# Eight-expert MLP: two matmuls with biases and ReLU between

A Trainium2 kernel in Tile, and a series of changes to it. Each change is traced through the code, then its result is given.

For each of eight experts the kernel transposes `x` on TensorE, forms `hT` from `w1` with a ScalarE ReLU and bias, and multiplies `hT` by `w2` into PSUM accumulators seeded with `b2`. The loop over `s` runs `first_product(s)` for `s` below 8 and, from trip 3 on, `second_product(s - LAG)`. The weights, `b2` and experts 2 to 7 of `x` are loaded and cast to fp16 by DMAs on the gpsimd queue, kept in program order by `ordered`. The list `ring` gives each such load but those of expert 0's `w1` and of `b2`, and each output `flush` of experts 0 to 6, the trip at which it may be issued. Every tile tag has a fixed number of slots, and a new tile waits until all accesses of the tile that held its slot are done.

## The reference

~~~python
import numpy as np
def setup_inputs():
    n_experts, capacity, hidden, expert_hidden = 8, 256, 512, 2048
    return {
        "x": np.random.randn(n_experts, capacity, hidden).astype(np.float32),
        "w1": np.random.randn(n_experts, hidden, expert_hidden).astype(np.float32),
        "w2": np.random.randn(n_experts, expert_hidden, hidden).astype(np.float32),
        "b1": np.random.randn(n_experts, expert_hidden).astype(np.float32),
        "b2": np.random.randn(n_experts, hidden).astype(np.float32),
    }
def reference(x: np.ndarray, w1: np.ndarray, w2: np.ndarray,
              b1: np.ndarray, b2: np.ndarray) -> np.ndarray:
    h = np.matmul(x, w1) + b1[:, np.newaxis, :]
    h = np.maximum(h, 0)
    return (np.matmul(h, w2) + b2[:, np.newaxis, :]).astype(np.float32)
import numpy as _np_drawn
_drawn = setup_inputs
def setup_inputs():
    _np_drawn.random.seed(5911908)
    return _drawn()
~~~

## The kernel

This version passes the check below.

~~~python
from contextlib import ExitStack
import concourse.bass as bass
import concourse.tile as tile
from concourse import bass_utils, mybir
from concourse.masks import make_identity
from concourse._compat import with_exitstack
@with_exitstack
def kernel_body(
    ctx: ExitStack,
    tc: tile.TileContext,
    x: bass.AP,
    w1: bass.AP,
    w2: bass.AP,
    b1: bass.AP,
    b2: bass.AP,
    out: bass.AP,
):
    nc = tc.nc
    fp32 = mybir.dt.float32
    fp16 = mybir.dt.float16
    E, T, H = x.shape
    M = w1.shape[2]
    P = 128
    nTB = T // P
    nKC = H // P
    nJ = M // P
    HL = 320
    LAG = 3
    LATE = (5, 6)
    RING = (0, 1, 2, 3, 4) + LATE
    PARTS = {}
    nXF32 = 2
    def ordered(ins):
        return tc.keep_in_program_order(ins)
    singles = ctx.enter_context(tc.tile_pool(name="singles", bufs=1))
    w1_pool = ctx.enter_context(tc.tile_pool(name="w1", bufs=3))
    w2_pool = ctx.enter_context(tc.tile_pool(name="w2", bufs=3))
    w2t_pool = ctx.enter_context(tc.tile_pool(name="w2t", bufs=1))
    x_pool = ctx.enter_context(tc.tile_pool(name="xp", bufs=4))
    xT_pool = ctx.enter_context(tc.tile_pool(name="xTp", bufs=2))
    hT_pool = ctx.enter_context(tc.tile_pool(name="hT", bufs=LAG + 2))
    out_pool = ctx.enter_context(tc.tile_pool(name="outp", bufs=3))
    psum_x = ctx.enter_context(tc.tile_pool(name="psum_x", bufs=1, space=bass.MemoryType.PSUM))
    psum_h = ctx.enter_context(tc.tile_pool(name="psum_h", bufs=3, space=bass.MemoryType.PSUM))
    psum_o = ctx.enter_context(tc.tile_pool(name="psum_o", bufs=2, space=bass.MemoryType.PSUM))
    ident = singles.tile([P, P], fp32)
    ident16 = singles.tile([P, P], fp16)
    ones1 = singles.tile([1, P], fp16)
    b2_sb = singles.tile([1, E * H], fp16)
    b1_rows = singles.tile([E * 2, M // 2], fp32)
    b1T = singles.tile([P, nJ, E], fp32)
    x16 = [None] * E
    xT = [None] * E
    w1_sb = [None] * E
    w2_sb = [None] * E
    hT = [None] * E
    pending = {}
    def load_x(e):
        x16[e] = x_pool.tile([P, nTB, H], fp16, tag="x16", name="x16")
        ordered(nc.gpsimd.dma_start(
            out=x16[e], in_=x[e].rearrange("(p tb) h -> p tb h", tb=nTB)
        ))
    def load_w1(e):
        w1_sb[e] = w1_pool.tile([P, nKC, M], fp16, tag="w1", name="w1sb")
        ordered(nc.gpsimd.dma_start(
            out=w1_sb[e], in_=w1[e].rearrange("(p kc) m -> p kc m", kc=nKC)
        ))
    def load_w2(e):
        src = w2[e].rearrange("(p j) h -> p j h", j=nJ)
        w2_sb[e] = []
        t = w2_pool.tile([P, nJ, H], fp16, tag="w2", name="w2sb")
        step = nJ if e < E - 2 else nJ // 2
        for lo in range(0, nJ, step):
            ordered(nc.gpsimd.dma_start(out=t[:, lo : lo + step, :], in_=src[:, lo : lo + step, :]))
            w2_sb[e].append((lo, lo + step, 0, H, t[:, lo : lo + step, :]))
    def load_w2_piece(e, lo, hi, c0, c1):
        t = w2t_pool.tile([P, hi - lo, c1 - c0], fp16, tag=f"w2_{lo}_{c0}", name=f"w2_{lo}_{c0}")
        src = w2[e].rearrange("(p j) h -> p j h", j=nJ)
        ordered(nc.gpsimd.dma_start(out=t, in_=src[:, lo:hi, c0:c1]))
        if w2_sb[e] is None:
            w2_sb[e] = []
        w2_sb[e].append((lo, hi, c0, c1, t))
    def transposes(e):
        pt = psum_x.tile([P, nKC, T], fp16, tag="psx", name="psx")
        for kc in range(nKC):
            for tb in range(nTB):
                ordered(nc.tensor.transpose(
                    out=pt[:, kc, tb * P : (tb + 1) * P],
                    in_=x16[e][:, tb, :].rearrange("p (q kc) -> p q kc", kc=nKC)[:, :, kc],
                    identity=ident16,
                ))
        xT[e] = xT_pool.tile([P, nKC, T], fp16, tag="xT", name="xT")
        nc.vector.tensor_copy(out=xT[e], in_=pt)
    def first_product(e):
        hT[e] = hT_pool.tile([P, nJ, T], fp16, tag="hT", name="hT")
        for j in range(nJ):
            ph = psum_h.tile([P, T], fp32, tag="ph", name="ph")
            for kc in range(nKC):
                ordered(nc.tensor.matmul(
                    out=ph,
                    lhsT=w1_sb[e][:, kc, :].rearrange("p (q j) -> p q j", j=nJ)[:, :, j],
                    rhs=xT[e][:, kc, :],
                    start=(kc == 0),
                    stop=(kc == nKC - 1),
                ))
            nc.scalar.activation(
                out=hT[e][:, j, :],
                in_=ph,
                func=mybir.ActivationFunctionType.Relu,
                bias=b1T[:, j, e : e + 1],
                scale=1.0,
            )
            if j == nJ // 2 and e + 1 < E:
                transposes(e + 1)
    def flush(e):
        dst, src = pending.pop(e)
        ordered(nc.gpsimd.dma_start(out=dst, in_=src))
    def store(e, po, c0, c1, split):
        w = c1 - c0
        pool = out_pool if w == H else singles
        out_sb = pool.tile([P, nTB, w], fp32, tag=f"out{c0}_{w}", name=f"out{w}")
        nc.vector.tensor_copy(out=out_sb[:, 0, :], in_=po[0])
        nc.scalar.copy(out=out_sb[:, 1, :], in_=po[1])
        dst = out[e].rearrange("(p tb) h -> p tb h", tb=nTB)[:, :, c0:c1]
        if split and c1 == H:
            nc.sync.dma_start(out=dst[:, 0, :], in_=out_sb[:, 0, :])
            nc.scalar.dma_start(out=dst[:, 1, :], in_=out_sb[:, 1, :])
        elif e in RING:
            pending[e] = (dst, out_sb)
        else:
            step = P // PARTS.get(e, 1)
            for lo in range(0, P, step):
                nc.sync.dma_start(out=dst[lo : lo + step], in_=out_sb[lo : lo + step])
    def second_product(e):
        if e < E - 1:
            blocks = [(0, H, psum_o, "po")]
        else:
            blocks = [(0, HL, psum_o, "po"), (HL, H, psum_h, "ph")]
        acc = {}
        for c0, c1, pool, tag in blocks:
            for tb in range(nTB):
                t = pool.tile(
                    [P, c1 - c0], fp32, tag=tag if tag == "ph" else f"{tag}{tb}", name=f"acc{tb}"
                )
                acc[c0, tb] = t
                ordered(nc.tensor.matmul(
                    out=t,
                    lhsT=ones1,
                    rhs=b2_sb[0:1, e * H + c0 : e * H + c1],
                    start=True,
                    stop=False,
                ))
        for lo, hi, p0, p1, t in w2_sb[e]:
            mine = [b for b in blocks if p0 <= b[0] and b[1] <= p1]
            for tb in range(nTB):
                for j in range(lo, hi):
                    for c0, c1, _, _ in mine:
                        ordered(nc.tensor.matmul(
                            out=acc[c0, tb],
                            lhsT=hT[e][:, j, tb * P : (tb + 1) * P],
                            rhs=t[:, j - lo, c0 - p0 : c1 - p0],
                            start=False,
                            stop=(j == nJ - 1),
                        ))
            if hi == nJ:
                for c0, c1, _, _ in mine:
                    store(e, [acc[c0, tb] for tb in range(nTB)], c0, c1, e == E - 1)
    x32 = singles.tile([P, nXF32, nTB, H], fp32)
    for e in range(nXF32):
        (nc.sync if e == 0 else nc.scalar).dma_start(out=x32[:, e], max_dma_last_dim=2048, in_=x[e].rearrange("(p tb) h -> p tb h", tb=nTB))
    nc.scalar.dma_start(out=b1_rows, in_=b1.rearrange("e (s i) -> (e s) i", s=2))
    load_w1(0)
    ordered(nc.gpsimd.dma_start(
        out=b2_sb,
        in_=b2.rearrange("e h -> (e h)").rearrange("(o f) -> o f", o=1),
    ))
    make_identity(nc, ident)
    make_identity(nc, ident16)
    nc.vector.memset(ones1, 1.0)
    for e in range(nXF32):
        x16[e] = x_pool.tile([P, nTB, H], fp16, tag="x16", name="x16")
        nc.vector.tensor_copy(out=x16[e], in_=x32[:, e])
    pb = psum_x.tile([P, nJ, E, 2], fp32, tag="psx", name="pb")
    for j in range(nJ):
        for s in range(2):
            ordered(nc.tensor.matmul(
                out=pb[s * 64 : (s + 1) * 64, j, :, :],
                lhsT=b1_rows.rearrange("r (q j) -> r q j", j=nJ)[:, :, j],
                rhs=ident[0 : 2 * E, 0 : 2 * E],
                start=True,
                stop=True,
            ))
    for s in range(2):
        nc.vector.tensor_copy(
            out=b1T[s * 64 : (s + 1) * 64, :, :], in_=pb[s * 64 : (s + 1) * 64, :, :, s]
        )
    transposes(0)
    ring = []
    for s in range(1, E + LAG - 1):
        if s < E:
            if s >= nXF32:
                ring.append((s - 2, load_x, (s,)))
            ring.append((s - 2, load_w1, (s,)))
        if s >= LAG:
            ring.append((s - 2, load_w2, (s - LAG,)))
        if s >= 2 * LAG:
            ring.append((s - 2, flush, (s - 2 * LAG,)))
    e = E - LAG - 1
    for piece in (
        (0, 4, 0, H), (4, 7, 0, H), (7, 10, 0, H), (10, 12, 0, H),
        (12, 14, 0, HL), (14, 16, 0, HL), (12, 14, HL, H), (14, 16, HL, H),
    ):
        ring.append((0, load_w2_piece, (E - 1,) + piece))
        if e in RING and e not in LATE:
            ring.append((e + LAG + 1, flush, (e,)))
            e += 1
    for e in LATE:
        ring.append((e + LAG + 1, flush, (e,)))
    for s in range(E + LAG):
        while ring and ring[0][0] <= s:
            _, put, args = ring.pop(0)
            put(*args)
        if s < E:
            first_product(s)
        if s >= LAG:
            second_product(s - LAG)
    assert not ring and not pending
_INS = ['x', 'w1', 'w2', 'b1', 'b2']
_OUTS = [((8, 256, 512), 'float32')]
def kernel(**inputs):
    import numpy as _np
    import concourse.bacc as _bacc
    import concourse.tile as _tile
    from concourse import mybir as _mybir
    from concourse.bass_utils import run_bass_kernel_spmd as _run
    nc = _bacc.Bacc("TRN2", target_bir_lowering=False, num_devices=1)
    arrays, args = {}, []
    for name in _INS:
        a = _np.ascontiguousarray(inputs[name])
        if a.dtype.kind in "iu":
            a = a.astype(_np.int64)
        arrays[f"in_{name}_dram"] = a
        args.append(nc.dram_tensor(f"in_{name}_dram", a.shape, _mybir.dt.from_np(a.dtype), kind="ExternalInput").ap())
    for i, (shape, dtype) in enumerate(_OUTS):
        dt = _mybir.dt.from_np(_np.dtype(dtype))
        args.append(nc.dram_tensor(f"out_{i}_dram", shape, dt, kind="ExternalOutput").ap())
    with _tile.TileContext(nc) as tc:
        kernel_body(tc, *args)
    r = _run(nc, [arrays], core_ids=[0])
    got = tuple(r.results[0][f"out_{i}_dram"] for i in range(len(_OUTS)))
    return got[0]
~~~

## The check

Each version is built for the chip and then run in the instruction-level simulator with its race detector on. The run must end, and the outputs must be finite and agree with the reference within bounds. A version can fail by a data race (a PSUM bank conflict among them), a semaphore race, a deadlock, NaN or inf, wrong values, a read of memory that it has not written, or a refusal by the build. The simulator fills memory that was never written with NaN and refuses most reads of bytes that still belong to an earlier tile. Tile gives a tile its slot at its first write; tiles of one tag take their slots in the order in which the code first writes them, while other ready work may be reordered; a deadlock over slots is found when the kernel is built.

## Change 1, to the kernel above

~~~diff
--- before.py
+++ after.py
@@ -24,11 +24,8 @@
     nTB = T // P
     nKC = H // P
     nJ = M // P
-    HL = 320
+    HH = H // 2
     LAG = 3
-    LATE = (5, 6)
-    RING = (0, 1, 2, 3, 4) + LATE
-    PARTS = {}
     nXF32 = 2
     def ordered(ins):
         return tc.keep_in_program_order(ins)
@@ -39,7 +36,7 @@
     x_pool = ctx.enter_context(tc.tile_pool(name="xp", bufs=4))
     xT_pool = ctx.enter_context(tc.tile_pool(name="xTp", bufs=2))
     hT_pool = ctx.enter_context(tc.tile_pool(name="hT", bufs=LAG + 2))
-    out_pool = ctx.enter_context(tc.tile_pool(name="outp", bufs=3))
+    out_pool = ctx.enter_context(tc.tile_pool(name="outp", bufs=2))
     psum_x = ctx.enter_context(tc.tile_pool(name="psum_x", bufs=1, space=bass.MemoryType.PSUM))
     psum_h = ctx.enter_context(tc.tile_pool(name="psum_h", bufs=3, space=bass.MemoryType.PSUM))
     psum_o = ctx.enter_context(tc.tile_pool(name="psum_o", bufs=2, space=bass.MemoryType.PSUM))
@@ -68,18 +65,20 @@
     def load_w2(e):
         src = w2[e].rearrange("(p j) h -> p j h", j=nJ)
         w2_sb[e] = []
-        t = w2_pool.tile([P, nJ, H], fp16, tag="w2", name="w2sb")
-        step = nJ if e < E - 2 else nJ // 2
-        for lo in range(0, nJ, step):
-            ordered(nc.gpsimd.dma_start(out=t[:, lo : lo + step, :], in_=src[:, lo : lo + step, :]))
-            w2_sb[e].append((lo, lo + step, 0, H, t[:, lo : lo + step, :]))
-    def load_w2_piece(e, lo, hi, c0, c1):
-        t = w2t_pool.tile([P, hi - lo, c1 - c0], fp16, tag=f"w2_{lo}_{c0}", name=f"w2_{lo}_{c0}")
-        src = w2[e].rearrange("(p j) h -> p j h", j=nJ)
-        ordered(nc.gpsimd.dma_start(out=t, in_=src[:, lo:hi, c0:c1]))
-        if w2_sb[e] is None:
-            w2_sb[e] = []
-        w2_sb[e].append((lo, hi, c0, c1, t))
+        if e < E - 1:
+            t = w2_pool.tile([P, nJ, H], fp16, tag="w2", name="w2sb")
+            step = nJ if e < E - 2 else nJ // 2
+            for lo in range(0, nJ, step):
+                ordered(nc.gpsimd.dma_start(out=t[:, lo : lo + step, :], in_=src[:, lo : lo + step, :]))
+                w2_sb[e].append((lo, lo + step, 0, H, t[:, lo : lo + step, :]))
+            return
+        for lo, hi, c0, c1 in (
+            (0, 4, 0, H), (4, 8, 0, H), (8, 12, 0, H), (12, 14, 0, H),
+            (14, 16, 0, HH), (14, 16, HH, H),
+        ):
+            t = w2t_pool.tile([P, hi - lo, c1 - c0], fp16, tag=f"w2_{lo}_{c0}", name=f"w2_{lo}_{c0}")
+            ordered(nc.gpsimd.dma_start(out=t, in_=src[:, lo:hi, c0:c1]))
+            w2_sb[e].append((lo, hi, c0, c1, t))
     def transposes(e):
         pt = psum_x.tile([P, nKC, T], fp16, tag="psx", name="psx")
         for kc in range(nKC):
@@ -113,29 +112,26 @@
             if j == nJ // 2 and e + 1 < E:
                 transposes(e + 1)
     def flush(e):
-        dst, src = pending.pop(e)
-        ordered(nc.gpsimd.dma_start(out=dst, in_=src))
+        for dst, src in pending.pop(e, ()):
+            ordered(nc.gpsimd.dma_start(out=dst, in_=src))
     def store(e, po, c0, c1, split):
         w = c1 - c0
-        pool = out_pool if w == H else singles
-        out_sb = pool.tile([P, nTB, w], fp32, tag=f"out{c0}_{w}", name=f"out{w}")
+        out_sb = out_pool.tile([P, nTB, w], fp32, tag=f"out{w}", name=f"out{w}")
         nc.vector.tensor_copy(out=out_sb[:, 0, :], in_=po[0])
         nc.scalar.copy(out=out_sb[:, 1, :], in_=po[1])
         dst = out[e].rearrange("(p tb) h -> p tb h", tb=nTB)[:, :, c0:c1]
-        if split and c1 == H:
+        if split:
             nc.sync.dma_start(out=dst[:, 0, :], in_=out_sb[:, 0, :])
             nc.scalar.dma_start(out=dst[:, 1, :], in_=out_sb[:, 1, :])
-        elif e in RING:
-            pending[e] = (dst, out_sb)
+        elif e + LAG < E:
+            pending[e] = [(dst, out_sb)]
         else:
-            step = P // PARTS.get(e, 1)
-            for lo in range(0, P, step):
-                nc.sync.dma_start(out=dst[lo : lo + step], in_=out_sb[lo : lo + step])
+            nc.sync.dma_start(out=dst, in_=out_sb)
     def second_product(e):
         if e < E - 1:
             blocks = [(0, H, psum_o, "po")]
         else:
-            blocks = [(0, HL, psum_o, "po"), (HL, H, psum_h, "ph")]
+            blocks = [(0, HH, psum_o, "po"), (HH, H, psum_h, "ph")]
         acc = {}
         for c0, c1, pool, tag in blocks:
             for tb in range(nTB):
@@ -195,36 +191,31 @@
             out=b1T[s * 64 : (s + 1) * 64, :, :], in_=pb[s * 64 : (s + 1) * 64, :, :, s]
         )
     transposes(0)
-    ring = []
-    for s in range(1, E + LAG - 1):
+    loads = []
+    for s in range(1, E + LAG):
         if s < E:
             if s >= nXF32:
-                ring.append((s - 2, load_x, (s,)))
-            ring.append((s - 2, load_w1, (s,)))
+                loads.append((load_x, s))
+            loads.append((load_w1, s))
         if s >= LAG:
-            ring.append((s - 2, load_w2, (s - LAG,)))
-        if s >= 2 * LAG:
-            ring.append((s - 2, flush, (s - 2 * LAG,)))
-    e = E - LAG - 1
-    for piece in (
-        (0, 4, 0, H), (4, 7, 0, H), (7, 10, 0, H), (10, 12, 0, H),
-        (12, 14, 0, HL), (14, 16, 0, HL), (12, 14, HL, H), (14, 16, HL, H),
-    ):
-        ring.append((0, load_w2_piece, (E - 1,) + piece))
-        if e in RING and e not in LATE:
-            ring.append((e + LAG + 1, flush, (e,)))
-            e += 1
-    for e in LATE:
-        ring.append((e + LAG + 1, flush, (e,)))
+            loads.append((load_w2, s - LAG))
+            if s >= 2 * LAG:
+                loads.append((flush, s - 2 * LAG))
+    n = 0
+    def issue_until(done):
+        nonlocal n
+        while n < len(loads) and not done():
+            loads[n][0](loads[n][1])
+            n += 1
     for s in range(E + LAG):
-        while ring and ring[0][0] <= s:
-            _, put, args = ring.pop(0)
-            put(*args)
+        issue_until(lambda: (
+            (min(s + 2, E - 1) < E and w1_sb[min(s + 2, E - 1)] is not None)
+            and (s + 2 < LAG or w2_sb[min(s + 2 - LAG, E - 1)] is not None)
+        ))
         if s < E:
             first_product(s)
         if s >= LAG:
             second_product(s - LAG)
-    assert not ring and not pending
 _INS = ['x', 'w1', 'w2', 'b1', 'b2']
 _OUTS = [((8, 256, 512), 'float32')]
 def kernel(**inputs):
~~~

The change folds the last `w2` pieces into `load_w2`, splits the last expert at `HH`, cuts `out_pool` to two buffers, and drives loads and flushes through `issue_until`. Two things are to be checked: whether each tile of tag `out512` gets its slot back from a `flush` issued before the store that reuses it, and whether `issue_until` reaches the `flush` of every expert put in `pending`.

`out_pool` has two slots, so `store(e)` under tag `out512` needs the slot of an earlier expert, that of expert `e - 2` where the slots come free in order. At `s` = 5 `issue_until` calls `flush(0)` on its way to `load_w2(4)`, and `store(2)` is written later in that trip. At `s` = 6, 7 and 8 it calls `flush(1)`, `flush(2)` and `flush(3)`, each ahead of `store(3)`, `store(4)` and `store(5)`. Those slots are read before they are reused.

`loads` ends with `load_w2` of 7 and then `flush` of 4. `store(4)` runs at `s` = 7; `e + LAG < E` is 7 < 8, so it only fills `pending[4]` and starts no DMA. At `s` = 8 `issue_until` calls `flush(3)` and `load_w2(7)`. That sets `w2_sb[7]`, `done()` becomes true, and `n` stops at the last entry. At `s` = 9 and 10 `min(s + 2 - LAG, E - 1)` is 7 again, so `done()` is true at once.

`flush(4)` is never called, and no other line writes `out[4]`. All of expert 4's output is memory that was never written, which is NaN in the simulator.

Verdict: it produces NaN or inf.

Result: the version produced NaN or inf.

~~~text
output 0 (8, 256, 512): relative error nan (under 2e-2 is asked for); farthest at (4, 0, 0): nan for 525.9523315429688; 131072 of 1048576 elements are not finite
~~~

## Change 2, to the kernel above

~~~diff
--- before.py
+++ after.py
@@ -39,7 +39,7 @@
     x_pool = ctx.enter_context(tc.tile_pool(name="xp", bufs=4))
     xT_pool = ctx.enter_context(tc.tile_pool(name="xTp", bufs=2))
     hT_pool = ctx.enter_context(tc.tile_pool(name="hT", bufs=LAG + 2))
-    out_pool = ctx.enter_context(tc.tile_pool(name="outp", bufs=3))
+    out_pool = ctx.enter_context(tc.tile_pool(name="outp", bufs=4))
     psum_x = ctx.enter_context(tc.tile_pool(name="psum_x", bufs=1, space=bass.MemoryType.PSUM))
     psum_h = ctx.enter_context(tc.tile_pool(name="psum_h", bufs=3, space=bass.MemoryType.PSUM))
     psum_o = ctx.enter_context(tc.tile_pool(name="psum_o", bufs=2, space=bass.MemoryType.PSUM))
~~~

The change raises `out_pool` from three buffers to four. Two things are to be checked: whether all SBUF pools together, with a fourth slot for tag `out0_512`, fit in the usable bytes of a partition, and whether each `flush` in `ring` still follows the `store` that fills its `pending` entry and reads a tile that still owns its slot.

Per partition, `singles` takes 25.5 KiB: `b2_sb` 8, `x32` 8, `b1_rows` 4, the last expert's two output tiles 4, and the identities, `ones1` and `b1T` 1.5. The tags `w1` and `w2` take 48 each, the eight `w2t_pool` pieces 16, `x16` 8, `xT` 4 and `hT` 40. A `[P, nTB, H]` fp32 tile is 4 KiB, so four slots of `out0_512` take 16. The sum is 205.5 KiB. The Trainium skill's page "SBUF — State Buffer" leaves 224 − 16 = 208 KiB usable, so the fourth slot fits.

`store(e)` runs in trip `s` = `e + 3`. The entries of `ring` release `flush(0)` to `flush(3)` at `s` = 4 to 7 and `flush(4)`, `flush(5)`, `flush(6)` at 8, 9 and 10, which is trip `e + 4` each time. No entry in front of them has a later trip, so none is held back, and every `pending.pop(e)` comes one trip after its store and finds its tile. The slot of expert `e` is next wanted by `store(e + 4)` in trip `e + 7`, three trips after its `flush` was written, so the DMA reads a tile that still owns its slot.

Verdict: it passes the check.

Result: the version passed the check.

## Change 3, to the kernel above

~~~diff
--- before.py
+++ after.py
@@ -39,7 +39,7 @@
     x_pool = ctx.enter_context(tc.tile_pool(name="xp", bufs=4))
     xT_pool = ctx.enter_context(tc.tile_pool(name="xTp", bufs=2))
     hT_pool = ctx.enter_context(tc.tile_pool(name="hT", bufs=LAG + 2))
-    out_pool = ctx.enter_context(tc.tile_pool(name="outp", bufs=3))
+    out_pool = ctx.enter_context(tc.tile_pool(name="outp", bufs=2))
     psum_x = ctx.enter_context(tc.tile_pool(name="psum_x", bufs=1, space=bass.MemoryType.PSUM))
     psum_h = ctx.enter_context(tc.tile_pool(name="psum_h", bufs=3, space=bass.MemoryType.PSUM))
     psum_o = ctx.enter_context(tc.tile_pool(name="psum_o", bufs=2, space=bass.MemoryType.PSUM))
~~~

The change lowers `out_pool` from three buffers to two. Two things are to be checked: whether for every expert `e` from 2 to 6 the `flush` of expert `e - 2` is issued before the copies of `store(e)` need its slot, and whether no load ahead of that `flush` in the ordered gpsimd queue waits on work that itself needs that slot.

`store(e)` runs in trip `e + 3` and, with two slots of `out0_512`, needs the slot of expert `e - 2`. `ring` releases `flush(0)` to `flush(4)` at `s` = 4, 5, 6, 7 and 8, so `flush(e - 2)` is written in trip `e + 2`. `store(2)` to `store(6)` run in trips 5 to 9, each one trip later. Expert 7 uses tags of its own in `singles`. Every reuse follows the DMA that empties the slot.

Ahead of `flush(0)` at `s` = 4 stand `load_x(6)`, `load_w1(6)` and `load_w2(3)`. They need slots last read by `transposes(2)`, `first_product(3)` and `second_product(0)`, all traced by trip 3, while `store(2)` comes in trip 5. Ahead of `flush(1)`, `load_x(7)` waits on `transposes(3)` of trip 2, and `load_w1(7)` and `load_w2(4)` wait on `first_product(4)` and `second_product(1)` of trip 4; `store(3)` is in trip 6.

`load_w2(5)` before `flush(2)` and `load_w2(6)` before `flush(3)` wait on the matmuls of experts 2 and 3; the stores wanting those flushes are of experts 4 and 5. The piece before `flush(4)` has an unused tag. Every wait points backwards, so no circle forms.

Verdict: it passes the check.

Result: the version passed the check.

## Change 4, to the kernel above

~~~diff
--- before.py
+++ after.py
@@ -24,11 +24,8 @@
     nTB = T // P
     nKC = H // P
     nJ = M // P
-    HL = 320
     LAG = 3
-    LATE = (5, 6)
-    RING = (0, 1, 2, 3, 4) + LATE
-    PARTS = {}
+    LATE = (4, 5, 6)
     nXF32 = 2
     def ordered(ins):
         return tc.keep_in_program_order(ins)
@@ -72,14 +69,14 @@
         step = nJ if e < E - 2 else nJ // 2
         for lo in range(0, nJ, step):
             ordered(nc.gpsimd.dma_start(out=t[:, lo : lo + step, :], in_=src[:, lo : lo + step, :]))
-            w2_sb[e].append((lo, lo + step, 0, H, t[:, lo : lo + step, :]))
-    def load_w2_piece(e, lo, hi, c0, c1):
-        t = w2t_pool.tile([P, hi - lo, c1 - c0], fp16, tag=f"w2_{lo}_{c0}", name=f"w2_{lo}_{c0}")
+            w2_sb[e].append((lo, lo + step, t[:, lo : lo + step, :]))
+    def load_w2_piece(e, lo, hi):
+        t = w2t_pool.tile([P, hi - lo, H], fp16, tag=f"w2_{lo}", name=f"w2_{lo}")
         src = w2[e].rearrange("(p j) h -> p j h", j=nJ)
-        ordered(nc.gpsimd.dma_start(out=t, in_=src[:, lo:hi, c0:c1]))
+        ordered(nc.gpsimd.dma_start(out=t, in_=src[:, lo:hi, :]))
         if w2_sb[e] is None:
             w2_sb[e] = []
-        w2_sb[e].append((lo, hi, c0, c1, t))
+        w2_sb[e].append((lo, hi, t))
     def transposes(e):
         pt = psum_x.tile([P, nKC, T], fp16, tag="psx", name="psx")
         for kc in range(nKC):
@@ -115,56 +112,34 @@
     def flush(e):
         dst, src = pending.pop(e)
         ordered(nc.gpsimd.dma_start(out=dst, in_=src))
-    def store(e, po, c0, c1, split):
-        w = c1 - c0
-        pool = out_pool if w == H else singles
-        out_sb = pool.tile([P, nTB, w], fp32, tag=f"out{c0}_{w}", name=f"out{w}")
+    def store(e, po):
+        out_sb = out_pool.tile([P, nTB, H], fp32, tag="out", name="out")
         nc.vector.tensor_copy(out=out_sb[:, 0, :], in_=po[0])
         nc.scalar.copy(out=out_sb[:, 1, :], in_=po[1])
-        dst = out[e].rearrange("(p tb) h -> p tb h", tb=nTB)[:, :, c0:c1]
-        if split and c1 == H:
-            nc.sync.dma_start(out=dst[:, 0, :], in_=out_sb[:, 0, :])
-            nc.scalar.dma_start(out=dst[:, 1, :], in_=out_sb[:, 1, :])
-        elif e in RING:
+        dst = out[e].rearrange("(p tb) h -> p tb h", tb=nTB)
+        if e < E - 1:
             pending[e] = (dst, out_sb)
         else:
-            step = P // PARTS.get(e, 1)
-            for lo in range(0, P, step):
-                nc.sync.dma_start(out=dst[lo : lo + step], in_=out_sb[lo : lo + step])
+            nc.sync.dma_start(out=dst, in_=out_sb)
     def second_product(e):
-        if e < E - 1:
-            blocks = [(0, H, psum_o, "po")]
-        else:
-            blocks = [(0, HL, psum_o, "po"), (HL, H, psum_h, "ph")]
-        acc = {}
-        for c0, c1, pool, tag in blocks:
-            for tb in range(nTB):
-                t = pool.tile(
-                    [P, c1 - c0], fp32, tag=tag if tag == "ph" else f"{tag}{tb}", name=f"acc{tb}"
-                )
-                acc[c0, tb] = t
-                ordered(nc.tensor.matmul(
-                    out=t,
-                    lhsT=ones1,
-                    rhs=b2_sb[0:1, e * H + c0 : e * H + c1],
-                    start=True,
-                    stop=False,
-                ))
-        for lo, hi, p0, p1, t in w2_sb[e]:
-            mine = [b for b in blocks if p0 <= b[0] and b[1] <= p1]
+        po = []
+        for tb in range(nTB):
+            t = psum_o.tile([P, H], fp32, tag=f"po{tb}", name=f"po{tb}")
+            po.append(t)
+            ordered(nc.tensor.matmul(
+                out=t, lhsT=ones1, rhs=b2_sb[0:1, e * H : (e + 1) * H], start=True, stop=False,
+            ))
+        for lo, hi, t in w2_sb[e]:
             for tb in range(nTB):
                 for j in range(lo, hi):
-                    for c0, c1, _, _ in mine:
-                        ordered(nc.tensor.matmul(
-                            out=acc[c0, tb],
-                            lhsT=hT[e][:, j, tb * P : (tb + 1) * P],
-                            rhs=t[:, j - lo, c0 - p0 : c1 - p0],
-                            start=False,
-                            stop=(j == nJ - 1),
-                        ))
-            if hi == nJ:
-                for c0, c1, _, _ in mine:
-                    store(e, [acc[c0, tb] for tb in range(nTB)], c0, c1, e == E - 1)
+                    ordered(nc.tensor.matmul(
+                        out=po[tb],
+                        lhsT=hT[e][:, j, tb * P : (tb + 1) * P],
+                        rhs=t[:, j - lo, :],
+                        start=False,
+                        stop=(j == nJ - 1),
+                    ))
+        store(e, po)
     x32 = singles.tile([P, nXF32, nTB, H], fp32)
     for e in range(nXF32):
         (nc.sync if e == 0 else nc.scalar).dma_start(out=x32[:, e], max_dma_last_dim=2048, in_=x[e].rearrange("(p tb) h -> p tb h", tb=nTB))
@@ -205,15 +180,8 @@
             ring.append((s - 2, load_w2, (s - LAG,)))
         if s >= 2 * LAG:
             ring.append((s - 2, flush, (s - 2 * LAG,)))
-    e = E - LAG - 1
-    for piece in (
-        (0, 4, 0, H), (4, 7, 0, H), (7, 10, 0, H), (10, 12, 0, H),
-        (12, 14, 0, HL), (14, 16, 0, HL), (12, 14, HL, H), (14, 16, HL, H),
-    ):
-        ring.append((0, load_w2_piece, (E - 1,) + piece))
-        if e in RING and e not in LATE:
-            ring.append((e + LAG + 1, flush, (e,)))
-            e += 1
+    for lo, hi in ((0, 4), (4, 8), (8, 12), (12, 14), (14, 16)):
+        ring.append((0, load_w2_piece, (E - 1, lo, hi)))
     for e in LATE:
         ring.append((e + LAG + 1, flush, (e,)))
     for s in range(E + LAG):
~~~

The change gives the last expert full-width blocks and pieces, stores it from `nc.sync` through `out_pool`, and flushes experts 4 to 6 after all pieces. Two things are to be checked: whether each store of tag `out`, the last expert's included, finds a slot released by an earlier `flush`, and whether every entry of `ring` is issued after its `pending` tile exists and before the loop ends.

All eight outputs use tag `out` with three slots, so `store(e)` in trip `e + 3` needs the slot of expert `e - 3`. The first part of `ring` releases `flush(0)` to `flush(3)` at `s` = 4 to 7, and the `LATE` loop releases `flush(4)`, `flush(5)` and `flush(6)` at 8, 9 and 10. `flush(e - 3)` is therefore written in trip `e + 1`, two trips before `store(e)`. For the last expert, `store(7)` in trip 10 takes the slot of expert 4, flushed in trip 8. Every reuse has its flush in front.

`flush(e)` comes in trip `e + 4` and `store(e)` fills `pending[e]` in trip `e + 3`, so each `pop` finds its entry. `ring` has 32 entries. Trips 0 to 3 pop three each (12), trips 4 and 5 four each (20), trip 6 two (22). Trip 7 pops `load_w2(6)`, `flush(3)` and the five pieces (29), and trips 8, 9 and 10 pop one flush each (32).

The pieces cover rows 0–4, 4–8, 8–12, 12–14 and 14–16 before `second_product(7)`, so its sixteen `j` are complete when `store(e, po)` follows.

Verdict: it passes the check.

Result: the version passed the check.

## Change 5, on top of change 4

~~~diff
--- before.py
+++ after.py
@@ -36,7 +36,7 @@
     x_pool = ctx.enter_context(tc.tile_pool(name="xp", bufs=4))
     xT_pool = ctx.enter_context(tc.tile_pool(name="xTp", bufs=2))
     hT_pool = ctx.enter_context(tc.tile_pool(name="hT", bufs=LAG + 2))
-    out_pool = ctx.enter_context(tc.tile_pool(name="outp", bufs=3))
+    out_pool = ctx.enter_context(tc.tile_pool(name="outp", bufs=2))
     psum_x = ctx.enter_context(tc.tile_pool(name="psum_x", bufs=1, space=bass.MemoryType.PSUM))
     psum_h = ctx.enter_context(tc.tile_pool(name="psum_h", bufs=3, space=bass.MemoryType.PSUM))
     psum_o = ctx.enter_context(tc.tile_pool(name="psum_o", bufs=2, space=bass.MemoryType.PSUM))
~~~

The change lowers `out_pool`, which now holds all eight experts' outputs under tag `out`, from three buffers to two. Two things are to be checked: whether the `flush` of expert `e - 2` precedes `store(e)` for every `e` from 2 to 7, and whether the flushes placed behind the last expert's pieces in the gpsimd queue can proceed without waiting on a store that needs their slots.

`store(e)` runs in trip `e + 3` and, with two slots of tag `out`, takes the slot of expert `e - 2`. `ring` releases `flush(0)` to `flush(3)` at `s` = 4 to 7, and the `LATE` loop releases `flush(4)`, `flush(5)` and `flush(6)` at 8, 9 and 10. `flush(e - 2)` is thus written at the head of trip `e + 2`, and `store(e)` one trip later. For `e` = 7 that is `flush(5)` in trip 9 against `store(7)` in trip 10. The order holds for all six reuses.

Trip 7 issues `load_w2(6)`, `flush(3)` and then five pieces, whose tags `w2_0`, `w2_4`, `w2_8`, `w2_12` and `w2_14` are each written once with one slot, so no piece waits for a slot. `load_w2(6)` waits on `second_product(3)` of trip 6.

Behind the pieces, besides its place in the queue, `flush(4)` needs only the copies of `store(4)`, `flush(5)` those of `store(5)`, and `flush(6)` those of `store(6)`. `store(4)` in turn needs `flush(2)`, `store(5)` needs `flush(3)`, and `store(6)` needs `flush(4)`, each earlier in the queue than the flush of that store. No flush waits on a store that needs its own slot.

Verdict: it passes the check.

Result: the version passed the check.

## Change 6, on top of change 5

~~~diff
--- before.py
+++ after.py
@@ -36,7 +36,7 @@
     x_pool = ctx.enter_context(tc.tile_pool(name="xp", bufs=4))
     xT_pool = ctx.enter_context(tc.tile_pool(name="xTp", bufs=2))
     hT_pool = ctx.enter_context(tc.tile_pool(name="hT", bufs=LAG + 2))
-    out_pool = ctx.enter_context(tc.tile_pool(name="outp", bufs=2))
+    out_pool = ctx.enter_context(tc.tile_pool(name="outp", bufs=4))
     psum_x = ctx.enter_context(tc.tile_pool(name="psum_x", bufs=1, space=bass.MemoryType.PSUM))
     psum_h = ctx.enter_context(tc.tile_pool(name="psum_h", bufs=3, space=bass.MemoryType.PSUM))
     psum_o = ctx.enter_context(tc.tile_pool(name="psum_o", bufs=2, space=bass.MemoryType.PSUM))
~~~

The change raises `out_pool` from two buffers to four. Two things are to be checked: whether four slots of tag `out` fit in a partition of SBUF beside the weight, `hT` and `singles` tiles, and whether the `flush` of expert `e - 4` is issued before `store(e)` takes its slot, for every `e` from 4 to 7.

A `[P, nTB, H]` fp32 tile is 2 × 512 × 4 bytes, or 4 KiB per partition, so four slots of tag `out` take 16 KiB. `singles` takes 21.5 KiB: `b2_sb` 8, `x32` 8, `b1_rows` 4, the identities, `ones1` and `b1T` 1.5. The tags `w1` and `w2` take 48 each, the five pieces 16, `x16` 8, `xT` 4 and `hT` 40. The total is 201.5 KiB, under the 208 KiB that the Trainium skill's page "SBUF — State Buffer" gives as usable. The pool fits.

`store(e)` runs in trip `e + 3` and takes the slot of expert `e - 4` when `e` is 4 or more. `ring` releases `flush(0)`, `flush(1)`, `flush(2)` and `flush(3)` at `s` = 4, 5, 6 and 7, while `store(4)` to `store(7)` run in trips 7 to 10. Each flush is written three trips before the store that takes its slot.

`flush(4)` to `flush(6)` come in trips 8 to 10, one trip after the store that fills their `pending` entry, and no later store wants their slots. Every output tile is read while it owns its slot.

Verdict: it passes the check.

Result: the version passed the check.
